# A change to a kernel

A Trainium2 kernel in raw Bass. Each change is traced through the code before it is run; then its result is given, and at the end why.

## The inputs

From the reference program:

~~~python
D_MODEL = 1024
BATCH = 1
SEQ = 512
DEPTH = 2
N_MIXERS = 2
HEAD_DIM = 128
N_MAIN_HEADS = 12
N_MEM_HEADS = 4
N_MEM = 256
INNER = (N_MAIN_HEADS + N_MEM_HEADS) * HEAD_DIM
MAIN_W = N_MAIN_HEADS * HEAD_DIM
MEM_W = N_MEM_HEADS * HEAD_DIM
RET_KEY_DIM = HEAD_DIM // 2
BLOCK_Q = 128
RET_CHUNK = 128
ROPE_BASE = 10000.0
EPS = 1e-6
NEG = -1e30
FOX_IN = 3 * MAIN_W + N_MAIN_HEADS + MEM_W + INNER
RET_IN = 2 * N_MAIN_HEADS * RET_KEY_DIM + MAIN_W + MEM_W + INNER
N_FOX = len(range(0, DEPTH, N_MIXERS))
N_RET = len(range(1, DEPTH, N_MIXERS))
DEPTH_2 = 1
GRID_W = 64
CTX_LEN = 256
D_HYENA = 512
D_GLA = D_MODEL - D_HYENA
GLA_HEADS = 4
GLA_DK = D_GLA // 2
GLA_DV = D_GLA
GLA_HEAD_DK = GLA_DK // GLA_HEADS
GLA_HEAD_DV = GLA_DV // GLA_HEADS
GATE_RANK = 16
GATE_NORMALIZER = 16.0
GLA_CHUNK = 64
SHORT_CONV = 3
FILTER_EMB = 33
FILTER_BANDS = (FILTER_EMB - 1) // 2
FILTER_HIDDEN = 64
FAST_DECAY_PCT = 0.3
SLOW_DECAY_PCT = 1.5
DECAY_TARGET = 1e-2
D_FF = 4 * D_MODEL
def setup_inputs(seed=0):
    out = dict(first_inputs(seed))
    for name, value in second_inputs(seed + 1).items():
        if name != "x":
            out[name + "_2"] = value
    return out
def setup_inputs(seed=0):
    import zlib
    import numpy as np
    out = dict(_drawn_inputs(seed))
    spreads = {}
    factors = {'mem_norm_g': 8.0,
     'ctx_2': 3.322,
     'c_ctx_2': 4.573,
     'conv_b_2': 4.389,
     'gk_w_fwd_2': 3.048,
     'gk_b_fwd_2': 8.0,
     'gk_w_bwd_2': 4.036,
     'gk_b_bwd_2': 8.0,
     'gla_norm_2': 8.0,
     'norm_mlp_2': 3.795}
    for name, (base, spread) in spreads.items():
        noise = np.random.default_rng([zlib.crc32(name.encode()), seed]).standard_normal(out[name].shape)
        drawn = base * np.exp(spread * noise) if base else spread * noise
        out[name] = __import__('jax').numpy.asarray(drawn.astype(out[name].dtype))
    for name, factor in factors.items():
        out[name] = (out[name] * factor).astype(out[name].dtype)
    return out
~~~

## The kernel

This version passes the check below. Parts that the changes do not touch are left out, as marked.

~~~python
import math
from contextlib import ExitStack
import numpy as np
import concourse.bass as bass
from concourse import mybir
ALU = mybir.AluOpType
ACT = mybir.ActivationFunctionType
AX = mybir.AxisListType
F32 = mybir.dt.float32
F32R = mybir.dt.float32r
BF16 = mybir.dt.bfloat16
U32 = mybir.dt.uint32
KB = 1024
BASE = 16640
NRAW, NW = 5, 3
T = 512
MAGIC = 12582912.0
TWO_PI_HI = 6.28125
TWO_PI_LO = 2.0 * math.pi - 6.28125
PI_BELOW = 3.1415925
PAR = {}
_at = 0
# ... lines 23 to 27 left out
NPAR = _at
class Count:
    def __init__(self, sem):
        self.sem, self.n = sem, 0
class Line:
    def __init__(self, count):
        self.count, self.work, self.seen = count, [], {}
    def wait(self, *marks):
        for c, v in marks:
            if self.seen.get(c, 0) < v:
                self.seen[c] = v
                self.work.append((None, c.sem, v))
    def quiet(self, f, *a, after=(), **k):
        self.wait(*after)
        self.work.append((f, a, k, None, 0))
    def do(self, f, *a, after=(), **k):
        self.wait(*after)
        self.count.n += 1
        self.work.append((f, a, k, self.count.sem, 1))
        return (self.count, self.count.n)
    def dma(self, f, dst, src, count, after=()):
        self.wait(*after)
        count.n += 16
        self.work.append((f, (dst, src), {}, count.sem, 16))
        return (count, count.n)
    def replay(self, eng):
        for w in self.work:
            if w[0] is None:
                eng.wait_ge(w[1], w[2])
            else:
                i = w[0](*w[1], **w[2])
                if w[3] is not None:
                    i.then_inc(w[3], w[4])
# ... lines 61 to 63 left out
    def __init__(self, ap):
        self.ap, self.free = ap, ()
def weight_plan():
    plan = []
    def pair(w, k0, k1, cols):
        for k in range(k0, k1, 4):
            plan.append(("w", w, k, cols))
    def ada(i):
        plan.append(("ada", i // 8, i % 8, None))
    left = list(range(47, -1, -1))
    for i in range(8):
        pair("kv%d" % (i // 4), 0, 8, (256 * (i % 4),))
    plan.append(("f", "fox", 0, None))
    for cols in [4620, 5132 + 1536, 4876, 5132 + 1792]:
        pair("fox", 0, 8, (cols,))
        ada(left.pop())
        ada(left.pop())
    for p in range(6):
        for cols in (1536 + 256 * p, 256 * p, 3072 + 256 * p, 5132 + 256 * p):
            pair("fox", 0, 8, (cols,))
            ada(left.pop())
            if p < 2:
                ada(left.pop())
    for n in range(4):
        for k in (12, 0, 4, 8):
            pair("out0", k, k + 4, (256 * n,))
            if left:
                ada(left.pop())
    for cols in [3072, 3584 + 1536, 3328, 3584 + 1792]:
        pair("ret", 0, 8, (cols,))
    for p in range(6):
        for cols in ((128 * p, 768 + 128 * p), (1536 + 256 * p,), (3584 + 256 * p,)):
            pair("ret", 0, 8, cols)
    for n in range(4):
        for k in (12, 0, 4, 8):
            pair("out1", k, k + 4, (256 * n,))
    for cols in (512, 1024, 768, 1280, 0, 256, 2560, 1536):
        pair("in2", 0, 8, (cols,))
    plan.append(("g", "in2", 0, None))
    for cols in (1792, 2048, 2304, 2816):
        pair("in2", 0, 8, (cols,))
    for n in range(4):
        pair("out2", 0, 8, (256 * n,))
    def up(g):
        for n in range(4):
            pair("up", 0, 8, (1024 * g + 256 * n,))
    def down(g):
        for n in range(4):
            pair("down", 8 * g, 8 * g + 8, (256 * n,))
    up(0)
    for g in range(1, 4):
        up(g)
        down(g - 1)
    down(3)
    return plan
def program(nc, a, out):
    with ExitStack() as stack:
        build(nc, a, out, stack)
def build(nc, a, out, stack):
    V, S, G, PE, SP = nc.vector, nc.scalar, nc.gpsimd, nc.tensor, nc.sync
    sems = []
    def count(name):
        c = Count(stack.enter_context(nc.semaphore(name)))
        sems.append(c)
        return c
    def at(name, shape, kb, dt=F32, extra=0):
        return nc.alloc_sbuf_tensor_at(name, shape, dt, offset=BASE + int(kb * KB) + extra)
    pe, dve, act, pool, sp = (Line(count("s_" + n)) for n in ("pe", "dve", "act", "pool", "sp"))
# ... lines 132 to 136 left out
    s_c = [count("s_c%d" % i) for i in range(12)]
    s_out = count("s_out")
    psum = stack.enter_context(nc.psum_tensor("banks", [128, 8, 512], F32))
# ... lines 140 to 142 left out
    X = at("X", [128, 8, T], 44)
    HH = at("HH", [128, 8, T], 60, F32R)
    HL = at("HL", [128, 8, T], 76, F32R)
    OH = at("OH", [128, 16, T], 92, F32R)
    OL = at("OL", [128, 16, T], 124, F32R)
# ... lines 148 to 161 left out
    eps, mod, modc = small["eps"], small["mod"], small["modc"]
    def P(name, i=0, n=1):
        o = PAR[name][0] + i
        return par[:, o:o + n]
    def copy(dst, src, after=()):
        return act.do(S.activation, dst, src, ACT.Copy, after=after)
    def copy_scaled(dst, src, scale, after=()):
        return act.do(S.activation, dst, src, ACT.Copy, scale=scale, after=after)
    def afn(dst, src, f, after=(), **k):
        return act.do(S.activation, dst, src, f, after=after, **k)
    def tt(dst, x, y, op, after=()):
        return dve.do(V.tensor_tensor, dst, x, y, op, after=after)
    def ts(dst, x, s1, s2, op0, op1=None, after=()):
        if op1 is None:
            return dve.do(V.tensor_scalar, dst, x, s1, None, op0, after=after)
        return dve.do(V.tensor_scalar, dst, x, s1, s2, op0, op1, after=after)
    def stt(dst, x, s, y, op0, op1, after=()):
        return dve.do(V.scalar_tensor_tensor, out=dst, in0=x, scalar=s, in1=y, op0=op0, op1=op1, after=after)
    def vcopy(dst, src, after=()):
        return dve.do(V.tensor_copy, dst, src, after=after)
    def mm(dst, w, x, start, stop, after=(), mark=False):
        f = pe.do if mark else pe.quiet
        return f(PE.matmul, dst, w, x, start=start, stop=stop, skip_group_check=True, after=after)
    def tr(dst, x, after=(), mark=False):
        f = pe.do if mark else pe.quiet
        return f(PE.transpose, dst, x, ident[:, :], after=after)
    bank = [Bank(psum[:, i, :]) for i in range(8)]
    lot = [0]
    def halves(t, h_dst, l_dst, after, bias=None):
        if bias is None:
            m = copy(h_dst, t, after=after)
            lot[0] += 1
            if lot[0] % 3:
                return pool.do(G.tensor_tensor, l_dst, t, h_dst.bitcast(F32), ALU.subtract, after=[m, *after])
            return tt(l_dst, t, h_dst.bitcast(F32), ALU.subtract, after=[m, *after])
        m = afn(h_dst, t, ACT.Identity, bias=bias, after=after)
        return stt(l_dst, t, bias, h_dst.bitcast(F32), ALU.add, ALU.subtract, after=[m, *after])
    plan = weight_plan()
    raw_free = [[] for _ in range(NRAW)]
    w_free = [[] for _ in range(NW)]
    landed, ready = {}, {}
    st = {"split": 0, "raw": 0, "take": 0, "nsplit": 0}
    later = []
    ada_acc = [at("ada0", [128, 1024], 140), at("ada1", [128, 1024], 144), at("ada2", [128, 1024], 201.5)]
    ada_mark, ada_free = [None, None, None], [[], [], []]
    silu_c = []
    def load_raw():
        i = st["raw"]
        if i >= len(plan):
            return
        st["raw"] += 1
        s = i % NRAW
        landed[i] = sp.dma(SP.dma_start, raw[:, s, :], a["wst"][i], s_raw[s], after=raw_free[s])
    def ada_reduce(which, dst, bias):
        def go():
            m = ada_mark[which]
            b = [bank[6], bank[7]]
            for h in range(2):
                for j in range(4):
                    k = tr(b[h].ap[:, 128 * j:128 * j + 128], ada_acc[which][:, 512 * h + 128 * j:512 * h + 128 * j + 128],
                           after=[m, *b[h].free], mark=(j == 3))
                r = dve.do(V.tensor_reduce, dst[:, 4 * h:4 * h + 4],
                           b[h].ap.rearrange("p (j q) -> p j q", j=4), AX.X, ALU.add, after=[k])
                b[h].free = [r]
            ada_free[which] = [k]
            ada_done.append(tt(dst, dst, bias, ALU.add, after=[r]))
# ... lines 228 to 260 left out
        m1 = copy(wh[:, q, :], raw[:, s, :], after=[m, *w_free[q]])
# ... lines 262 to 266 left out
    def take():
        u = st["take"]
        st["take"] += 1
        while st["nsplit"] <= u + 2 and split_next():
            pass
        while later and later[0][0] <= u:
            later.pop(0)[1]()
        return u % NW, ready[u]
    def release(q, m):
        w_free[q] = [m]
    def features(xh, xl, kts, n, first, last, after, banks, slot=None):
        q, m = slot or take()
        w = [wh[:, q, :].rearrange("p (k n) -> p k n", k=4), wl[:, q, :].rearrange("p (k n) -> p k n", k=4)]
# ... lines 280 to 291 left out
        if slot is None:
            release(q, e)
    def tokens(xh, xl, nt_tok, kh, after, banks, slot=None):
        q, m = slot or take()
        w = [wh[:, q, :].rearrange("p (k n) -> p k n", k=4), wl[:, q, :].rearrange("p (k n) -> p k n", k=4)]
# ... lines 297 to 308 left out
        return q, m, e
    def unit_f(xh, xl, n=T, after=(), banks=None):
        banks = banks or bank[0:2]
        for kh in range(2):
            features(xh, xl, range(4 * kh, 4 * kh + 4), n, kh == 0, kh == 1, after, banks)
    def unit_t(xh, xl, n=4, after=(), banks=None):
        banks = banks or bank[0:2]
        for kh in range(2):
            q, m, e = tokens(xh, xl, n, kh, after, banks)
            release(q, e)
    def take_128():
        q, m = take()
        w = [wh[:, q, :].rearrange("p (k n) -> p k n", k=8), wl[:, q, :].rearrange("p (k n) -> p k n", k=8)]
        return q, m, w
    def slot_128(q, m, w, xh, xl, n, after, b):
        for k in range(8):
            mm(b.ap[:, 0:n], w[0][:, k, :], xh[:, k, 0:n], k == 0, False, after=[m, after[k] if after else m, *b.free])
            mm(b.ap[:, 0:n], w[0][:, k, :], xl[:, k, 0:n], False, False)
            e = mm(b.ap[:, 0:n], w[1][:, k, :], xh[:, k, 0:n], False, k == 7, mark=(k == 7))
        b.done = e
        return e
    C0 = 167.5
    T1, T2 = at("T1", [128, T], C0 + 30), at("T2", [128, T], C0 + 32)
    R = at("R", [128, T], C0 + 38)
    ACC = at("ACC", [128, T], C0 + 24)
    ACC2 = at("ACC2", [128, T], C0 + 22)
    one = eps[:, 1:2]
    M = {}
    tfree = [[], []]
    turn = [0]
    def temp():
        turn[0] += 1
        i = turn[0] % 2
        return i, (T1, T2)[i], tfree[i]
    def add_square(t, n, first, after, acc=None, scale=1.0, name="acc"):
        acc = acc or ACC
        i, q, tf = temp()
        m = afn(q[:, 0:n], t, ACT.Square, after=[*after, *tf], scale=scale)
        if first:
            m = vcopy(acc[:, 0:n], q[:, 0:n], after=[m, *M.get(name + " free", [])])
        else:
            m = tt(acc[:, 0:n], acc[:, 0:n], q[:, 0:n], ALU.add, after=[m, M[name]])
        tfree[i] = [m]
        M[name] = m
    def rstd(src, after, n, dim, dst, dst_free, b):
        e = mm(b.ap[:, 0:n], ones[:, :], src, True, True, after=[*after, *b.free, M["cst"]], mark=True)
        m = afn(dst, b.ap[:, 0:n], ACT.Ln, after=[e, M["eps"], *dst_free], scale=1.0 / dim, bias=eps[:, 0:1])
        b.free = [m]
        return e, afn(dst, dst, ACT.Exp, after=[m], scale=-0.5)
    def acc_rstd(n, free=()):
        e, m = rstd(ACC[:, 0:n], [M["acc"]], n, 1024, R[:, 0:n], [*M.get("R free", []), *free], bank[6])
        M["acc free"] = [e]
        return m
    def normed(src, g, rm, n, xh, xl, after, bias=None, ks=range(8)):
        ms = []
        for k in ks:
            i, t, tf = temp()
            m = stt(t[:, 0:n], src[:, k, 0:n], g(k), R[:, 0:n], ALU.mult, ALU.mult, after=[rm, *tf, *after])
            h = halves(t[:, 0:n], xh[:, k, 0:n], xl[:, k, 0:n], [m, *after], None if bias is None else bias(k))
            tfree[i] = [h]
            ms.append(h)
        if ms:
            M["R free"] = [m]
        return Tiles(ms)
    MX = at("MX", [128, 8, 256], 148)
    MH, ML = at("MH", [128, 8, 256], 124, F32R), at("ML", [128, 8, 256], 132, F32R)
    maskf = at("maskf", [128, 128], 183.5)
    RM = at("RM", [128, 256], C0 + 8)
    m_par = sp.dma(SP.dma_start, par[:, :], a["par"], s_par)
    load_raw()
    m_mem = [sp.dma(SP.dma_start, MX[:, 4 * i:4 * i + 4, :], a["memT"][:, 4 * i:4 * i + 4, :], s_mem[i])
             for i in range(2)]
    load_raw()
    m_cst = sp.dma(SP.dma_start, ident[:, :], a["cst"][:, 0:128], s_c[0])
    m_cst = sp.dma(SP.dma_start, ones[:, :], a["cst"][:, 128:256], s_c[0])
    m_cst = sp.dma(SP.dma_start, maskf[:, :], a["cst"][:, 256:384], s_c[0])
    M["cst"], M["par"] = m_cst, m_par
    load_raw()
    m_x = sp.dma(SP.dma_start, X[:, :, :], a["xT"], s_x)
    for _ in range(NRAW - 3):
        load_raw()
    m = dve.do(V.memset, eps[:, 0:1], 1e-6)
    M["eps"] = dve.do(V.memset, one, 1.0)
    mem_h = Tiles()
    for k in range(8):
        m = copy_scaled(MH[:, k, :], MX[:, k, :], P("gm", k), [m_mem[k // 4], m_par])
        mem_h.append(stt(ML[:, k, :], MX[:, k, :], P("gm", k), MH[:, k, :].bitcast(F32), ALU.mult, ALU.subtract,
                         after=[m]))
        if k == 3:
            split_next()
    for k in range(8):
        add_square(MX[:, k, :], 256, k == 0, [m_mem[k // 4]])
    rcol = small["tq"]
    def mem_rstd():
        e, m = rstd(ACC[:, 0:256], [M["acc"]], 256, 1024, RM[:, :], [], bank[6])
        for t in range(2):
            e = mm(bank[7].ap[:, t:t + 1], ACC[:, 128 * t:128 * t + 128], ones[:, 0:1], t == 0, t == 1,
                   after=[*bank[7].free], mark=(t == 1))
        m2 = afn(rcol[:, 0:2], bank[7].ap[:, 0:2], ACT.Ln, after=[e], scale=1.0 / 1024, bias=eps[:, 0:1])
        bank[7].free = [m2]
        M["acc free"] = [e]
        return m, afn(rcol[:, 0:2], rcol[:, 0:2], ACT.Exp, after=[m2], scale=-0.5)
# ... lines 411 to 442 left out
    OFF = {0: 0, 1: T, 3: 896, 2: 1024}
    BK = {0: 2, 1: 3, 3: 3, 2: 4}
# ... lines 445 to 447 left out
    CB, CT = at("CB", [128, T], C0 + 26), at("CT", [128, T], C0 + 28)
    QSCALE = 1.0 / math.sqrt(128.0)
    mx, nmx, sm, rs = small["mx"], small["nmx"], small["sum"], small["rs"]
    def region(j):
        o = 0 if j != 3 else 384
        return bank[BK[j]], bank[BK[j]].ap[:, o:o + T - 128 * j]
    def gate_in(j, after, dst):
        i, t, tf = temp()
        m = afn(t[:, :], bank[j].ap, ACT.Tanh, after=[bank[j].done, *tf], scale=0.5)
        m = stt(dst, t[:, :], 1.0, bank[j].ap, ALU.add, ALU.mult, after=[m, *after])
        tfree[i] = [m]
        bank[j].free = [m]
        return m
    def store_v(after):
        es = []
        for t in range(2):
            dst, src = Vt[:, 2 * t:2 * t + 2, :], bank[t].ap.rearrange("p (t n) -> p t n", t=2)
            f = copy if t == 0 else vcopy
            es.append(f(dst, src, after=[bank[t].done, *after]))
            bank[t].free = [es[-1]]
        M["v"] = es
    def attend(h, v, b):
        for j in range(4):
            o = OFF[j]
            n = T - 128 * j
            e = mm(b.ap[:, 128 * j:T], v(j), PT[:, o:o + n], j == 0, j == 3,
                   after=[M["pt", j], *M["v"], *b.free], mark=(j == 3))
        M["o", h] = M["pt read"] = e
        M["v read"] = e
    def finish(tile, gate, gm, e, b):
        i, t, tf = temp()
        m = stt(t[:, :], b.ap, 0.5, gate, ALU.mult, ALU.mult, after=[e, *gm, *tf])
        b.free = [m]
        h = halves(t[:, :], OH[:, tile, :], OL[:, tile, :], [m])
        tfree[i] = [h]
        M["oh", tile] = h
        M["z read"] = m
# ... lines 485 to 507 left out
    def mem_turn(h):
        S4 = Sm.rearrange("p (i m) -> p i m", i=4)
        for j in range(2):
            b = bank[(4, 7)[j]]
            for i in range(4):
                e = tr(b.ap[:, 128 * i:128 * i + 128], S4[:, i, 128 * j:128 * j + 128],
                       after=[M["s"], *b.free], mark=(i == 3))
            M["pt", j] = (copy, vcopy)[j](PT[:, T * j:T * j + T], b.ap, after=[e, *M.get("pt readers", [])])
            b.free = [M["pt", j]]
        M["s read"] = [e]
    def mem_attend(l, h):
        b = bank[5]
        for j in range(2):
            e = mm(b.ap, vm[l][:, j, 128 * h:128 * h + 128], PT[:, T * j:T * j + T], j == 0, j == 1,
                   after=[M["pt", j], *b.free], mark=(j == 1))
        M["pt readers"] = [e]
        finish(12 + h, Zt[:, h % 2, :], [M["z", h % 2]], e, b)
    def project_out(l, steps):
        for n in range(4):
# ... lines 527 to 531 left out
            for j in range(2):
# ... lines 533 to 537 left out
                if l == 1:
                    add_square(X[:, t, :], T, t == 0, [m, *M["pt readers"]], ACC2, P("gf", t), "acc2")
    def store_q(j, scale, after):
        b = bank[j]
        M["q", j] = afn(Qt[:, j, :], b.ap, ACT.Copy, after=[b.done, *after], scale=scale)
        b.free = [M["q", j]]
# ... lines 544 to 572 left out
    bank[0].free = [m2]
# ... lines 574 to 586 left out
    bank[6].free = [M["cq"]]
# ... lines 588 to 594 left out
        bank[7].free = [cb]
# ... lines 596 to 604 left out
        free = {2: [], 3: [], 4: []}
# ... lines 606 to 624 left out
    BK_Q = {3: 2, 2: 3, 0: 3, 1: 4}
    OFF_Q = {3: 0, 2: 0, 0: 384, 1: 0}
    OFF_S = {3: 0, 2: T, 0: 896, 1: 1024}
# ... lines 628 to 641 left out
    def main_attend(h, b):
        attend(h, lambda j: Vt[:, j, 128 * (h % 2):128 * (h % 2) + 128], b)
        M["pt readers"] = [M["pt read"]]
    def fox_attend(h):
        main_attend(h, bank[5])
        finish(h, Zt[:, h % 2, :], [M["z", h % 2]], M["o", h], bank[5])
# ... lines 648 to 674 left out
    M["R free"] = [M["v read"], *M["R free"]]
    def next_h(g, bias=None, extra=()):
        rm = acc_rstd(T)
        return normed(X, g, rm, T, HH, HL, [M["x", 7], M["pe"], *extra], bias)
    M["pe"] = bank[1].done
    hs = next_h(lambda k: P("g1", k))
    QA, QB, KR = at("QA", [128, T], C0), at("QB", [128, T], C0 + 2), at("KR", [128, T], C0 + 4)
    QX, KX = at("QX", [128, T], C0 + 6), at("KX", [128, T], C0 + 16)
    QS, KS_ = at("QS", [128, T], C0 + 18), at("KSw", [128, T], C0 + 26)
    DT = [at("D%d" % i, [128, T], C0 + 34 + 2 * i) for i in range(2)]
    SQ = at("SQ", [128, T], C0 + 28)
    COS, SIN = at("COS", [128, T], 144), at("SIN", [128, T], 146)
# ... lines 687 to 690 left out
    def load_d(h):
        if h < 12:
            M["d"][h] = sp.dma(SP.dma_start, DT[h % 2][:, :], a["dec"][h], s_d[h % 2], after=d_free[h % 2])
# ... lines 694 to 704 left out
        bank[0].free, bank[1].free = [mq], [mk]
# ... lines 706 to 711 left out
        i, t, tf = temp()
        m1 = tt(t[:, :], QX[:, :], COS[:, :], ALU.mult, after=[mq, m_cos, *tf])
# ... lines 714 to 716 left out
        tfree[i] = [M["q"]]
        M["qx free"] = [M["q"]]
        i, t, tf = temp()
        m1 = tt(t[:, :], KX[:, :], COS[:, :], ALU.mult, after=[mk, *tf])
        m2 = tt(KS_[:, :], KS_[:, :], SIN[:, :], ALU.mult, after=[sk])
        M["k"] = tt(KR[:, :], t[:, :], KS_[:, :], ALU.add, after=[m1, m2])
        tfree[i] = [M["k"]]
# ... lines 724 to 742 left out
    def ret_attend(h):
        b = bank[(5, 7)[h % 2]]
        main_attend(h, b)
        M["sq"] = afn(SQ[:, :], b.ap, ACT.Square, after=[M["o", h], *M.get("sq free", [M["pe"]])])
    def ret_norm(h):
        e, m = rstd(SQ[:, :], [M["sq"]], T, 128, R[:, :], M["R free"], bank[6])
        M["sq free"] = [e]
        m = tt(R[:, :], R[:, :], Zt[:, h % 2, :], ALU.mult, after=[m, M["z", h % 2]])
        finish(h, R[:, :], [m], m, bank[(5, 7)[h % 2]])
        M["R free"] = [M["z read"]]
# ... lines 753 to 771 left out
    UR, US = at("UR", [128, 4, T], C0), at("US", [128, 4, T], C0 + 8)
    FW = at("FW", [128, 3, 128], C0 + 18)
    FO, FH, EN = at("FO", [128, 1024], 156), at("FH", [128, T], 160), at("EN", [128, T], 162)
    FA, FZ, DEL = at("FA", [128, T], C0 + 26), at("FZ", [128, T], C0 + 34), at("DEL", [128, T], C0 + 36)
# ... lines 776 to 782 left out
    W = FZ
    def filter_layer(l):
        e = mm(bank[2].ap, FW[:, l, :], fs["src"][:, :], True, True, after=[fs["m"], *bank[2].free], mark=True)
        m = ts(FH[:, :], bank[2].ap, P("fb", l), P("fr"), ALU.add, ALU.mult, after=[e, *loads])
        bank[2].free = [m]
        m2 = ts(FA[:, :], FH[:, :], 0.5 / math.pi, MAGIC, ALU.mult, ALU.add, after=[m])
        m2 = ts(FA[:, :], FA[:, :], MAGIC, None, ALU.subtract, after=[m2])
        m = stt(FH[:, :], FA[:, :], -TWO_PI_HI, FH[:, :], ALU.mult, ALU.add, after=[m2])
        m = stt(FH[:, :], FA[:, :], -TWO_PI_LO, FH[:, :], ALU.mult, ALU.add, after=[m])
        m = ts(FH[:, :], FH[:, :], PI_BELOW, -PI_BELOW, ALU.min, ALU.max, after=[m])
        fs["m"] = afn(FH[:, :], FH[:, :], ACT.Sin, after=[m])
        fs["src"], fs["w"] = FH, [e]
    def filter_taps(t):
        es = [mm(bank[2 + d].ap, FH[:, 128 * t:128 * t + 128], FO[:, T * d:T * d + T], True, True,
                 after=[fs["m"], m_fo, *bank[2 + d].free], mark=True) for d in range(2)]
        m_w = afn(W[:, :], DEL[:, :], ACT.Exp, after=[m_fo, *fs["w"]], scale=P("nt", t))
        m0 = tt(FA[:, :], bank[2].ap, W[:, :], ALU.mult, after=[es[0], m_w, *fs["hp"][-1:]])
        m1 = tt(A1[:, :], bank[3].ap, W[:, :], ALU.mult, after=[es[1], m_w])
        bank[2].free, bank[3].free = [m0], [m1]
# ... lines 802 to 817 left out
    def filter_norm():
        for c in range(4):
            e = mm(bank[4].ap[:, c:c + 1], EN[:, 128 * c:128 * c + 128], ones[:, 0:1], c == 0, c == 3,
                   after=[M["en"], *bank[4].free], mark=(c == 3))
        m = afn(chs, bank[4].ap[:, 0:4], ACT.Ln, after=[e], bias=eps[:, 0:1])
        bank[4].free = [m]
        m = afn(chs, chs, ACT.Exp, after=[m], scale=-0.5)
        M["chs"] = ts(chs, chs, 4.0 / 1024.0, None, ALU.mult, after=[m])
        fs["en"] = e
    steps = {(0, 0): [lambda: ret_attend(11)], (0, 2): [lambda: ret_norm(11)], (3, 1): [filter_norm]}
    for i, at_step in enumerate(((1, 0), (1, 1), (1, 2))):
        steps[at_step] = [lambda i=i: filter_layer(i)]
    for i, at_step in enumerate(((2, 0), (2, 1), (2, 2), (3, 0))):
        steps[at_step] = [lambda i=i: filter_taps(i)]
    project_out(1, steps)
    m_hp, en_read = fs["hp"], fs["en"]
    PEL = bank[1].done
    FT, IT = at("FT", [128, 4, 2, 256], 124), at("IT", [128, 2, 2, T], 132)
    KS = at("KS", [128, 8, T], 140)
    UT = at("UT", [128, 4, T], 156)
    UK = at("UK", [128, 4, T], C0 + 16)
    X1 = at("X1", [128, 2, T], C0 + 26)
    m_ft = sp.dma(SP.dma_start, FT[:, :, :, :], a["dft"], s_c[5], after=[PEL])
    m_it = sp.dma(SP.dma_start, IT[:, :, :, :], a["idft"], s_c[10])
    gx, gxc, gx2 = small["gx"], small["gxc"], small["gx2"]
    stt(gx[:, :], mod[:, 8:16], 1.0, P("gmix", 0, 8), ALU.add, ALU.mult, after=ada_done)
    stt(gx2[:, :], mod[:, 32:40], 1.0, P("gmlp", 0, 8), ALU.add, ALU.mult)
    M["gx"] = stt(gxc[:, :], modc[:, 8:16], 1.0, P("gmix", 0, 8), ALU.add, ALU.mult)
    e2 = mm(bank[7].ap, ones[:, :], ACC2[:, :], True, True, after=[M["acc2"], *bank[7].free], mark=True)
    rm = acc_rstd(T)
    i, t, tf = temp()
    m = tt(t[:, :], R[:, :], R[:, :], ALU.mult, after=[rm, *tf])
    m = tt(t[:, :], bank[7].ap, t[:, :], ALU.mult, after=[m, e2])
    bank[7].free, tfree[i] = [m], [m]
    R2 = at("R2", [128, T], C0 + 20)
    m = afn(R2[:, :], t[:, :], ACT.Ln, after=[m], scale=1.0 / 1024, bias=eps[:, 0:1])
    tfree[i] = [m]
    rm2 = afn(R2[:, :], R2[:, :], ACT.Exp, after=[m], scale=-0.5)
    x_h = Tiles()
    for k in range(8):
        M["x", k] = stt(X[:, k, :], X[:, k, :], P("gf", k), R[:, :], ALU.mult, ALU.mult, after=[rm, M["x", 7]])
        i, t, tf = temp()
        m = stt(t[:, :], X[:, k, :], gx[:, k:k + 1], R2[:, :], ALU.mult, ALU.mult, after=[rm2, *tf, M["x", k], M["gx"]])
        h = halves(t[:, :], HH[:, k, :], HL[:, k, :], [m, PEL], mod[:, k:k + 1])
        tfree[i] = [h]
        x_h.append(h)
    M["R free"], r2_read = [M["x", 7]], m
    def phases(x_cos, x_sin, ft, after, banks):
        es = []
        for n, (x, cs, k0) in enumerate(((x_cos, 0, 0), (x_cos, 0, 2), (x_sin, 1, 0), (x_sin, 1, 2))):
            b = banks[n]
            for k in (k0, k0 + 1):
                e = mm(b.ap, FT[:, k, cs, 128 * ft:128 * ft + 128], x[:, k, :], k == k0, k == k0 + 1,
                       after=[m_ft, *after, *b.free], mark=(k == k0 + 1))
            es.append(e)
        return es
    for ft in range(2):
        banks = bank[2:6] if ft == 0 else [bank[0], bank[1], bank[6], bank[7]]
        es = phases(UR, US, ft, [m_hp[-1]], banks)
        for n in range(4):
            m = (copy, vcopy)[n % 2](KS[:, 4 * ft + n, :], banks[n].ap, after=[es[n], PEL])
            banks[n].free = [m]
            M["k", ft, n] = m
    for k in range(2):
        e = mm(bank[2].ap[0:1, :], FT[:, k, 1, 0:1], UR[:, k, :], k == 0, k == 1, after=[*bank[2].free], mark=(k == 1))
    M["k", 0, 2] = vcopy(KS[0:1, 2, :], bank[2].ap[0:1, :], after=[e, M["k", 0, 2]])
    bank[2].free = [M["k", 0, 2]]
    k_done = e
    def conv(j, c, dst, after):
        b3, d3 = (v.rearrange("p (r w) -> p r w", w=64) for v in (bank[j].ap, dst))
        m = afn(dst, bank[j].ap, ACT.Identity, after=[bank[j].done, *after], scale=P("cw", 12 + c), bias=P("cb", c))
        m = stt(d3[:, :, 1:64], b3[:, :, 0:63], P("cw", c), d3[:, :, 1:64], ALU.mult, ALU.add, after=[m])
        m = stt(d3[:, :, 0:63], b3[:, :, 1:64], P("cw", 24 + c), d3[:, :, 0:63], ALU.mult, ALU.add, after=[m])
        bank[j].free = [m]
        return m
    for half in range(2):
        unit_f(HH, HL, T, x_h)
        x1 = [conv(j, 4 + 2 * half + j, X1[:, j, :], [M["acc free"][0], m_hp[-1], k_done, e2]) for j in range(2)]
        unit_f(HH, HL)
        for j in range(2):
            c = 2 * half + j
            i, t, tf = temp()
            m = conv(j, 8 + c, t[:, :], tf)
            m = tt(UT[:, c, :], t[:, :], X1[:, j, :], ALU.mult, after=[m, x1[j], en_read])
            tfree[i] = [m]
            b = bank[2 + c]
            for k in range(4):
                ut = UT[:, c, :].rearrange("p (n two) -> p two n", two=2)[:, k // 2, 128 * (k % 2):128 * (k % 2) + 128]
                e = tr(b.ap[:, 128 * k:128 * k + 128], ut, after=[m, *b.free], mark=(k == 3))
            M["uk", c] = (copy, vcopy)[j](UK[:, :, 128 * c:128 * c + 128], b.ap.rearrange("p (k q) -> p k q", k=4),
                                          after=[e, k_done, r2_read])
            b.free = [M["uk", c]]
    us = [M["uk", c] for c in range(4)]
    Y = at("Y", [128, 8, T], C0)
    TM = [at("TM%d" % n, [128, T], C0 + o) for n, o in enumerate((26, 28, 34, 36))]
    tm_free, tm_turn = [[m], [m], [m_hp[-1]], [m_hp[-1]]], [0]
    def times(b, k, after, dst=None):
        if dst is not None:
            return None, dst, tt(dst, b.ap, k, ALU.mult, after=after)
        tm_turn[0] += 1
        n = tm_turn[0] % 4
        return n, TM[n][:, :], tt(TM[n][:, :], b.ap, k, ALU.mult, after=[*after, *tm_free[n]])
    def product(ft, banks, es):
        ec, oc, ez, oz = zip(banks, es)
        kec, koc, kez, koz = (KS[:, 4 * ft + n, :] for n in range(4))
        ks = [M["k", ft, n] for n in range(4)]
        for n, op, parts in ((2, ALU.add, ((ec, kez), (ez, kec), (oc, koz), (oz, koc))),
                             (3, ALU.add, ((ec, koz), (ez, koc), (oc, kez), (oz, kec))),
                             (0, ALU.subtract, ((ec, kec), (oc, koc), (ez, kez), (oz, koz))),
                             (1, ALU.subtract, ((ec, koc), (oc, kec), (ez, koz), (oz, kez)))):
            y = Y[:, 4 * ft + n, :]
            _, _, m0 = times(parts[0][0][0], parts[0][1], [parts[0][0][1], *ks, k_done], y)
            n1, t1, m1 = times(parts[1][0][0], parts[1][1], [parts[1][0][1]])
            m0 = tt(y, y, t1, ALU.add, after=[m0, m1])
            tm_free[n1] = [m0]
            n2, t2, m2 = times(parts[2][0][0], parts[2][1], [parts[2][0][1]])
            n3, t3, m3 = times(parts[3][0][0], parts[3][1], [parts[3][0][1]])
            if ft == 0 and n == 0:
                m3 = tt(Y[0:1, 2, :], t2[0:1, :], t3[0:1, :], ALU.subtract, after=[m3, m2, M["y", 0, 2]])
                M["y", 0, 2] = m3
            m3 = tt(t2, t2, t3, ALU.add, after=[m2, m3])
            if ft == 0 and n == 1:
                m3 = M["y", 0, 3] = vcopy(Y[0:1, 3, :], t2[0:1, :], after=[m3, M["y", 0, 3]])
            if ft == 0 and n < 2:
                m3 = dve.do(V.memset, t2[0:1, :], 0.0, after=[m3])
            tm_free[n3] = [m3]
            m = pool.do(G.tensor_tensor, y, y, t2, op, after=[m3, m0])
            tm_free[n2] = [m]
            M["y", ft, n] = m
        for b in banks:
            b.free = [m2, m3]
    banks = [bank[2:6], [bank[6], bank[7], bank[2], bank[3]]]
    es = [None, None]
    es[0] = phases(UK, UK, 0, us, banks[0])
    product(0, banks[0], es[0])
    es[1] = phases(UK, UK, 1, us, banks[1])
    product(1, banks[1], es[1])
    uk_read = es[1][3]
    x0 = []
    for half in range(2):
        bb = bank[0:2] if half == 0 else bank[4:6]
        unit_f(HH, HL, banks=bb)
        for j in range(2):
            x0.append(conv(4 * half + j, 2 * half + j, UK[:, 2 * half + j, :], [uk_read]))
    YH, YL = at("YH", [128, 8, T], 92, F32R), at("YL", [128, 8, T], 108, F32R)
    for c in range(4):
        b = bank[(2, 3, 6, 7)[c]]
        for par_ in range(2):
            for cs in range(2):
                for ft in range(2):
                    last = par_ == 1 and cs == 1 and ft == 1
                    e = mm(b.ap[:, 256 * par_:256 * par_ + 256], Y[:, 4 * ft + 2 * cs + par_, 128 * c:128 * c + 128],
                           IT[:, ft, cs, 256 * par_:256 * par_ + 256], par_ + cs + ft == 0, last,
                           after=[M["y", ft, 2 * cs + par_], m_it, *b.free], mark=last)
        i, t, tf = temp()
        m1 = afn(t[:, :].rearrange("p (n two) -> p two n", two=2), b.ap.rearrange("p (two n) -> p two n", two=2),
                 ACT.Copy, after=[e, M["chs"], *tf], scale=chs[:, c:c + 1])
        b.free = [m1]
        m1 = stt(t[:, :], UT[:, c, :], P("hb", c), t[:, :], ALU.mult, ALU.add, after=[m1])
        m1 = tt(t[:, :], t[:, :], UK[:, c, :], ALU.mult, after=[m1, *x0])
        tfree[i] = [halves(t[:, :], YH[:, c, :], YL[:, c, :], [m1])]
        M["yh", c] = tfree[i][0]
    inv_done, x0_read = e, m1
    CX = at("CX", [128, 8, 256], 140)
    CH, CL = at("CH", [128, 8, 256], 124, F32R), at("CL", [128, 8, 256], 132, F32R)
    m_cx = sp.dma(SP.dma_start, CX[:, :, :], a["ctxT"], s_c[7], after=[inv_done])
    qT, kT = at("qT", [128, 2, T], 140), at("kT", [128, 2, T], 144)
    KK, VV = at("KK", [128, 4, 256], 148), at("VV", [128, 4, T], 152)
    GR, GW = at("GR", [128, T], 160), at("GW", [128, 2, 256], 162)
    OG, LG = at("OG", [128, 4, T], C0), at("LG", [128, 2, 4, 256], C0 + 8)
    KC, VC = at("KC", [128, 2, 256], C0 + 16), at("VC", [128, 2, T], C0 + 18)
    LC, GC = at("LC", [128, 2, 2, 256], C0 + 22), at("GC", [128, 256], C0 + 26)
    MS = at("MS", [128, 6, 128], C0 + 34)
    unit_f(HH, HL)
    for j in range(2):
        M["og", j] = gate_in(j, [inv_done], OG[:, j, :])
    for k in range(8):
        add_square(CX[:, k, :], 256, k == 0, [m_cx, x0_read])
    rm = acc_rstd(256)
    c_h = normed(CX, lambda k: gxc[:, k:k + 1], rm, 256, CH, CL, [inv_done, M["gx"]], lambda k: modc[:, k:k + 1])
    cx_read = M["R free"][0]
    wide = [x0_read, cx_read, M["acc free"][0]]
    m_gw = sp.dma(SP.dma_start, GW[:, :, :], a["gkw"], s_c[8], after=wide)
    m_ms = sp.dma(SP.dma_start, MS[:, :, :], a["masks"], s_c[9])
    unit_f(HH, HL)
    for j in range(2):
        m = act.do(S.activation, qT[:, j, :], bank[j].ap, ACT.Copy, scale=0.125, after=[bank[j].done, cx_read])
        bank[j].free = [m]
        M["qT", j] = m
    q, m, w = take_128()
    slot_128(q, m, w, HH, HL, T, (), bank[0])
    e = slot_128(q, m, w, CH, CL, 256, c_h, bank[1])
    release(q, e)
    m = copy(GR[:, :], bank[0].ap, after=[bank[0].done, *wide])
    bank[0].free = [m]
    g1 = dve.do(V.memset, GR[32:33, :], 1.0, after=[m])
    m = copy(GC[:, :], bank[1].ap[:, 0:256], after=[e])
    bank[1].free = [m]
    g2 = dve.do(V.memset, GC[32:33, :], 1.0, after=[m])
    def log_gates(b, src, t0, d, dst, ready):
        for t in range(2):
            e = mm(b.ap[:, 256 * t:256 * t + 256], src[:, 128 * (t0 + t):128 * (t0 + t) + 128], GW[:, d, :], t == 0, t == 1,
                   after=[ready, m_gw, *b.free], mark=(t == 1))
        i, t, tf = temp()
        m = afn(t[:, :], b.ap, ACT.Abs, after=[e, *tf])
        m = afn(t[:, :], t[:, :], ACT.Exp, after=[m], scale=-1.0)
        m = afn(t[:, :], t[:, :], ACT.Ln, after=[m], bias=one)
        m = stt(dst, b.ap, 0.0, t[:, :], ALU.min, ALU.subtract, after=[m, *wide])
        tfree[i] = [m]
        b.free = [m]
        return m
# ... lines 1029 to 1032 left out
    def both(kh, fm, b_ctx):
        q, m = take()
        if fm:
            features(HH, HL, range(4 * kh, 4 * kh + 4), T, kh == 0, kh == 1, (), bank[0:2], (q, m))
        else:
            tokens(HH, HL, 4, kh, (), bank[0:2], (q, m))
        _, _, e = tokens(CH, CL, 2, kh, c_h, [b_ctx], (q, m))
        release(q, e)
# ... lines 1041 to 1044 left out
        bank[j].free = [M["kT", j]]
    M["kc"] = copy(KC[:, :, :], bank[4].ap.rearrange("p (t n) -> p t n", t=2), after=[bank[4].done, *wide])
    bank[4].free = [M["kc"]]
    for half in range(2):
# ... lines 1049 to 1056 left out
        bank[4].free = [M["vc", half]]
# ... lines 1058 to 1071 left out
    QG = [[at("QG%d%d" % (d, h), [128, T], 60 + 4 * d + 2 * h) for h in range(2)] for d in range(2)]
    KI = [at("KI%d" % d, [128, T], 68 + 2 * d) for d in range(2)]
    KE = [[at("KE%d%d" % (d, h), [128, 4, 128], 72 + 4 * d + 2 * h) for h in range(2)] for d in range(2)]
    EP = [at("EP%d" % d, [128, T], 80 + 2 * d) for d in range(2)]
    AT = [at("AT%d" % d, [128, T], 84 + 2 * d) for d in range(2)]
    KEC = at("KEC", [128, 2, 128], 88)
    EM = [at("EM%d" % n, [128, T], o) for n, o in enumerate((89, 160, 162))]
    em_free, em_turn = [[h_dead], [M["lg"]], [M["lg"]]], [0]
    SS = [at("SS%d" % d, [128, 8, 256], 124 + 8 * d) for d in range(2)]
# ... lines 1081 to 1094 left out
    def em():
        em_turn[0] += 1
        n = em_turn[0] % 3
        return n, EM[n], em_free[n]
# ... lines 1099 to 1104 left out
        m1 = afn(EP[d][:, :], b.ap, ACT.Exp, after=[e, *qg_free[d]], scale=0.0625)
        n, x, xf = em()
        m2 = afn(x[:, :], b.ap, ACT.Exp, after=[e, *xf], scale=-0.0625)
        b.free = [m2]
# ... lines 1109 to 1121 left out
        b.free = [m2]
# ... lines 1123 to 1144 left out
        b.free = [M["ss", d]]
    def gla_step(i, d, n):
        c = n if d == 0 else 7 - n
        b = bank[6 + d]
        e = mm(b.ap[:, 0:256], KE[d][c % 2][:, c // 2, :], VV[:, c // 2, 256 * i:256 * i + 256], True, True,
               after=[M["ke", d], *vs, *b.free], mark=True)
        last = 64 * c + (63 if d == 0 else 0)
        M["ss", d] = stt(SS[d][:, n + 1, :], SS[d][:, n, :], EP[d][:, last:last + 1], b.ap[:, 0:256],
                         ALU.mult, ALU.add, after=[e, M["ss", d], M["ep", d]])
        b.free = [M["ss", d]]
    def gla_scores(h):
        for d in range(2):
            b = bank[2 + d]
            for t in range(4):
                c = slice(128 * t, 128 * t + 128)
                e = mm(b.ap[:, c], KI[d][:, c], QG[d][h][:, c], t == 0, t == 3,
                       after=[M["qk", d], *b.free], mark=(t == 3))
            mask = MS[:, d:d + 1, :].bitcast(U32).to_broadcast([128, 4, 128])
            m = dve.do(V.copy_predicated, AT[d][:, :].rearrange("p (t n) -> p t n", t=4), mask,
                       b.ap.rearrange("p (t n) -> p t n", t=4), after=[e, *at_free[d]])
            b.free = [m]
            M["at", d] = m
# ... lines 1167 to 1180 left out
        it, t, tf = temp()
# ... lines 1182 to 1187 left out
        e2, m = rstd(t[:, :], [m], T, 128, R[:, :], M["R free"], bank[6 + h])
        m = stt(R[:, :], R[:, :], P("gn"), OG[:, head, :], ALU.mult, ALU.mult, after=[m, M["og", head]])
        tfree[it] = [e2]
        it, t, tf = temp()
        m = stt(t[:, :], b.ap, 0.5, R[:, :], ALU.mult, ALU.mult, after=[m, *tf])
        b.free = [m]
        M["R free"] = [m]
        M["yh", 4 + head] = halves(t[:, :], YH[:, 4 + head, :], YL[:, 4 + head, :], [m])
        tfree[it] = [M["yh", 4 + head]]
# ... lines 1197 to 1228 left out
    rm = acc_rstd(T)
    x_h = normed(X, lambda k: gx2[:, k:k + 1], rm, T, HH, HL, [M["x", 7], y_dead], lambda k: mod[:, 24 + k:25 + k])
    FHI = [at("FHI%d" % g, [128, 8, T], 92 + 32 * g, F32R) for g in range(2)]
    FLO = [at("FLO%d" % g, [128, 8, T], 108 + 32 * g, F32R) for g in range(2)]
    f_free = [[y_dead], [y_dead]]
    def up(g):
        for n in range(4):
            unit_f(HH, HL, T, x_h)
            for j in range(2):
                i, t, tf = temp()
                m = afn(t[:, :], bank[j].ap, ACT.Relu, after=[bank[j].done, *tf])
                bank[j].free = [m]
                m = tt(t[:, :], t[:, :], t[:, :], ALU.mult, after=[m])
                k = 2 * n + j
                M["f", g, k] = halves(t[:, :], FHI[g % 2][:, k, :], FLO[g % 2][:, k, :], [m, *f_free[g % 2]])
                tfree[i] = [M["f", g, k]]
# ... lines 1245 to 1263 left out
    rm = acc_rstd(T)
    for k in range(8):
        m = stt(X[:, k, :], X[:, k, :], P("gfin", k), R[:, :], ALU.mult, ALU.mult, after=[rm, M["x", 7]])
        stored = sp.dma(SP.dma_start, out[:, k, :], X[:, k, :], s_out, after=[m])
    sp.wait(stored)
    with nc.Block() as block:
        @block.tensor
        def _(eng):
            pe.replay(eng)
        @block.vector
        def _(eng):
            dve.replay(eng)
        @block.scalar
        def _(eng):
            act.replay(eng)
        @block.gpsimd
        def _(eng):
            pool.replay(eng)
        @block.sync
        def _(eng):
            sp.replay(eng)
def constants():
# ... lines 1286 to 1316 left out
    fz = np.concatenate([z, np.tile(delta[None], (128, 1))], 1)
# ... lines 1318 to 1323 left out
    def feats(v, w=None):
        v = v.reshape(-1)
        w = w or v.size // 128
        o = np.zeros((128 * w,), v.dtype)
        o[:v.size] = v
        return o.reshape(w, 128).T
    f32 = np.float32
    par = np.zeros((128, NPAR), f32)
    def put(name, v):
        o, w = PAR[name]
        par[:v.shape[0], o:o + v.shape[1]] = v
# ... lines 1335 to 1362 left out
    def turned(v):
        return np.ascontiguousarray(v[0].T.reshape(8, 128, -1).transpose(1, 0, 2))
# ... lines 1365 to 1377 left out
def kernel(**inputs):
    import concourse.bacc as bacc
    from concourse.bass_utils import run_bass_kernel_spmd
    nc = bacc.Bacc("TRN2", target_bir_lowering=False, num_devices=1)
    arrays = layout(inputs)
    aps = {k: nc.dram_tensor(k + "_dram", v.shape, mybir.dt.from_np(v.dtype), kind="ExternalInput").ap()
           for k, v in arrays.items()}
    out = nc.dram_tensor("out_dram", (128, 8, T), F32, kind="ExternalOutput").ap()
    program(nc, aps, out)
    r = run_bass_kernel_spmd(nc, [{k + "_dram": v for k, v in arrays.items()}], core_ids=[0])
    y = r.results[0]["out_dram"]
    return np.ascontiguousarray(y.transpose(2, 1, 0).reshape(1, T, 1024))
~~~

## The check

Each version is built for the chip and then run in the instruction-level simulator with its race detector on. The run must end, and the outputs must be finite and agree with the reference within bounds. A version can fail by a data race, a semaphore race, a deadlock, NaN or inf, wrong values, a read of memory that it has not written, or a refusal by the build. The simulator fills memory that was never written with NaN and refuses most reads of bytes that still belong to an earlier tile.

## Change 1, to the kernel above

~~~diff
--- before.py
+++ after.py
@@ -188,14 +188,18 @@
     bank = [Bank(psum[:, i, :]) for i in range(8)]
     lot = [0]
     def halves(t, h_dst, l_dst, after, bias=None):
+        return low_half(t, h_dst, l_dst, high_half(t, h_dst, after, bias), after, bias)
+    def high_half(t, h_dst, after, bias=None):
         if bias is None:
-            m = copy(h_dst, t, after=after)
-            lot[0] += 1
-            if lot[0] % 3:
-                return pool.do(G.tensor_tensor, l_dst, t, h_dst.bitcast(F32), ALU.subtract, after=[m, *after])
-            return tt(l_dst, t, h_dst.bitcast(F32), ALU.subtract, after=[m, *after])
-        m = afn(h_dst, t, ACT.Identity, bias=bias, after=after)
-        return stt(l_dst, t, bias, h_dst.bitcast(F32), ALU.add, ALU.subtract, after=[m, *after])
+            return copy(h_dst, t, after=after)
+        return afn(h_dst, t, ACT.Identity, bias=bias, after=after)
+    def low_half(t, h_dst, l_dst, m, after, bias=None):
+        if bias is not None:
+            return stt(l_dst, t, bias, h_dst.bitcast(F32), ALU.add, ALU.subtract, after=[m, *after])
+        lot[0] += 1
+        if lot[0] % 3:
+            return pool.do(G.tensor_tensor, l_dst, t, h_dst.bitcast(F32), ALU.subtract, after=[m, *after])
+        return tt(l_dst, t, h_dst.bitcast(F32), ALU.subtract, after=[m, *after])
     plan = weight_plan()
     raw_free = [[] for _ in range(NRAW)]
     w_free = [[] for _ in range(NW)]
@@ -359,17 +363,26 @@
         e, m = rstd(ACC[:, 0:n], [M["acc"]], n, 1024, R[:, 0:n], [*M.get("R free", []), *free], bank[6])
         M["acc free"] = [e]
         return m
-    def normed(src, g, rm, n, xh, xl, after, bias=None, ks=range(8)):
-        ms = []
+    def normed(src, g, rm, n, xh, xl, after, bias=None, ks=range(8), before=None, scale=None):
+        scale = scale or R
+        ms, low = Tiles(), []
+        def finish_low():
+            i, *a = low.pop()
+            ms.append(low_half(*a))
+            tfree[i] = [ms[-1]]
         for k in ks:
+            mb = [before(k)] if before else []
             i, t, tf = temp()
-            m = stt(t[:, 0:n], src[:, k, 0:n], g(k), R[:, 0:n], ALU.mult, ALU.mult, after=[rm, *tf, *after])
-            h = halves(t[:, 0:n], xh[:, k, 0:n], xl[:, k, 0:n], [m, *after], None if bias is None else bias(k))
-            tfree[i] = [h]
-            ms.append(h)
-        if ms:
+            m = stt(t[:, 0:n], src[:, k, 0:n], g(k), scale[:, 0:n], ALU.mult, ALU.mult, after=[rm, *tf, *after, *mb])
+            b = None if bias is None else bias(k)
+            mh = high_half(t[:, 0:n], xh[:, k, 0:n], [m, *after], b)
+            if low:
+                finish_low()
+            low.append((i, t[:, 0:n], xh[:, k, 0:n], xl[:, k, 0:n], mh, [m, *after], b))
+        if low:
+            finish_low()
             M["R free"] = [m]
-        return Tiles(ms)
+        return ms
     MX = at("MX", [128, 8, 256], 148)
     MH, ML = at("MH", [128, 8, 256], 124, F32R), at("ML", [128, 8, 256], 132, F32R)
     maskf = at("maskf", [128, 128], 183.5)
@@ -853,15 +866,13 @@
     m = afn(R2[:, :], t[:, :], ACT.Ln, after=[m], scale=1.0 / 1024, bias=eps[:, 0:1])
     tfree[i] = [m]
     rm2 = afn(R2[:, :], R2[:, :], ACT.Exp, after=[m], scale=-0.5)
-    x_h = Tiles()
-    for k in range(8):
-        M["x", k] = stt(X[:, k, :], X[:, k, :], P("gf", k), R[:, :], ALU.mult, ALU.mult, after=[rm, M["x", 7]])
-        i, t, tf = temp()
-        m = stt(t[:, :], X[:, k, :], gx[:, k:k + 1], R2[:, :], ALU.mult, ALU.mult, after=[rm2, *tf, M["x", k], M["gx"]])
-        h = halves(t[:, :], HH[:, k, :], HL[:, k, :], [m, PEL], mod[:, k:k + 1])
-        tfree[i] = [h]
-        x_h.append(h)
-    M["R free"], r2_read = [M["x", 7]], m
+    def final_norm(k):
+        M["x", k] = stt(X[:, k, :], X[:, k, :], P("gf", k), R[:, :], ALU.mult, ALU.mult, after=[rm, x_done])
+        return M["x", k]
+    x_done = M["x", 7]
+    x_h = normed(X, lambda k: gx[:, k:k + 1], rm2, T, HH, HL, [PEL, M["gx"]], lambda k: mod[:, k:k + 1],
+                 before=final_norm, scale=R2)
+    r2_read = M["R free"][0]
     def phases(x_cos, x_sin, ft, after, banks):
         es = []
         for n, (x, cs, k0) in enumerate(((x_cos, 0, 0), (x_cos, 0, 2), (x_sin, 1, 0), (x_sin, 1, 2))):
@@ -890,9 +901,23 @@
         m = stt(d3[:, :, 0:63], b3[:, :, 1:64], P("cw", 24 + c), d3[:, :, 0:63], ALU.mult, ALU.add, after=[m])
         bank[j].free = [m]
         return m
+    X0 = at("X0", [128, 4, T], 100)
+    def turn_u(c, m):
+        b = bank[2 + c]
+        for k in range(4):
+            ut = UT[:, c, :].rearrange("p (n two) -> p two n", two=2)[:, k // 2, 128 * (k % 2):128 * (k % 2) + 128]
+            e = tr(b.ap[:, 128 * k:128 * k + 128], ut, after=[m, *b.free], mark=(k == 3))
+        M["uk", c] = (copy, vcopy)[c % 2](UK[:, :, 128 * c:128 * c + 128], b.ap.rearrange("p (k q) -> p k q", k=4),
+                                          after=[e, k_done, r2_read])
+        b.free = [M["uk", c]]
+    x0, turns = [], []
     for half in range(2):
         unit_f(HH, HL, T, x_h)
         x1 = [conv(j, 4 + 2 * half + j, X1[:, j, :], [M["acc free"][0], m_hp[-1], k_done, e2]) for j in range(2)]
+        if half:
+            for f in turns:
+                f()
+        turns = []
         unit_f(HH, HL)
         for j in range(2):
             c = 2 * half + j
@@ -900,17 +925,15 @@
             m = conv(j, 8 + c, t[:, :], tf)
             m = tt(UT[:, c, :], t[:, :], X1[:, j, :], ALU.mult, after=[m, x1[j], en_read])
             tfree[i] = [m]
-            b = bank[2 + c]
-            for k in range(4):
-                ut = UT[:, c, :].rearrange("p (n two) -> p two n", two=2)[:, k // 2, 128 * (k % 2):128 * (k % 2) + 128]
-                e = tr(b.ap[:, 128 * k:128 * k + 128], ut, after=[m, *b.free], mark=(k == 3))
-            M["uk", c] = (copy, vcopy)[j](UK[:, :, 128 * c:128 * c + 128], b.ap.rearrange("p (k q) -> p k q", k=4),
-                                          after=[e, k_done, r2_read])
-            b.free = [M["uk", c]]
+            turns.append(lambda c=c, m=m: turn_u(c, m))
+    unit_f(HH, HL)
+    for f in turns:
+        f()
+    x0 += [conv(j, j, X0[:, j, :], [PEL]) for j in range(2)]
     us = [M["uk", c] for c in range(4)]
     Y = at("Y", [128, 8, T], C0)
-    TM = [at("TM%d" % n, [128, T], C0 + o) for n, o in enumerate((26, 28, 34, 36))]
-    tm_free, tm_turn = [[m], [m], [m_hp[-1]], [m_hp[-1]]], [0]
+    TM = [at("TM%d" % n, [128, T], 116 + 2 * n) for n in range(4)]
+    tm_free, tm_turn = [[PEL], [PEL], [PEL], [PEL]], [0]
     def times(b, k, after, dst=None):
         if dst is not None:
             return None, dst, tt(dst, b.ap, k, ALU.mult, after=after)
@@ -946,22 +969,22 @@
             M["y", ft, n] = m
         for b in banks:
             b.free = [m2, m3]
-    banks = [bank[2:6], [bank[6], bank[7], bank[2], bank[3]]]
-    es = [None, None]
-    es[0] = phases(UK, UK, 0, us, banks[0])
-    product(0, banks[0], es[0])
-    es[1] = phases(UK, UK, 1, us, banks[1])
-    product(1, banks[1], es[1])
-    uk_read = es[1][3]
-    x0 = []
-    for half in range(2):
-        bb = bank[0:2] if half == 0 else bank[4:6]
-        unit_f(HH, HL, banks=bb)
-        for j in range(2):
-            x0.append(conv(4 * half + j, 2 * half + j, UK[:, 2 * half + j, :], [uk_read]))
+    banks = [[bank[6], bank[7], bank[2], bank[3]], [bank[4], bank[5], bank[6], bank[7]]]
+    es = phases(UK, UK, 0, us, banks[0])
+    product(0, banks[0], es)
+    unit_f(HH, HL)
+    x0 += [conv(j, 2 + j, X0[:, 2 + j, :], [PEL]) for j in range(2)]
+    es = phases(UK, UK, 1, us, banks[1])
+    product(1, banks[1], es)
+    og_banks = bank[2:4]
+    unit_f(HH, HL, banks=og_banks)
+    CX = at("CX", [128, 8, 256], 140)
+    m_cx = sp.dma(SP.dma_start, CX[:, :, :], a["ctxT"], s_c[7], after=[M["y", ft, n] for ft in range(2) for n in range(4)])
+    for k in range(8):
+        add_square(CX[:, k, :], 256, k == 0, [m_cx])
     YH, YL = at("YH", [128, 8, T], 92, F32R), at("YL", [128, 8, T], 108, F32R)
     for c in range(4):
-        b = bank[(2, 3, 6, 7)[c]]
+        b = bank[4 + c]
         for par_ in range(2):
             for cs in range(2):
                 for ft in range(2):
@@ -974,13 +997,11 @@
                  ACT.Copy, after=[e, M["chs"], *tf], scale=chs[:, c:c + 1])
         b.free = [m1]
         m1 = stt(t[:, :], UT[:, c, :], P("hb", c), t[:, :], ALU.mult, ALU.add, after=[m1])
-        m1 = tt(t[:, :], t[:, :], UK[:, c, :], ALU.mult, after=[m1, *x0])
+        m1 = tt(t[:, :], t[:, :], X0[:, c, :], ALU.mult, after=[m1, *x0])
         tfree[i] = [halves(t[:, :], YH[:, c, :], YL[:, c, :], [m1])]
         M["yh", c] = tfree[i][0]
     inv_done, x0_read = e, m1
-    CX = at("CX", [128, 8, 256], 140)
     CH, CL = at("CH", [128, 8, 256], 124, F32R), at("CL", [128, 8, 256], 132, F32R)
-    m_cx = sp.dma(SP.dma_start, CX[:, :, :], a["ctxT"], s_c[7], after=[inv_done])
     qT, kT = at("qT", [128, 2, T], 140), at("kT", [128, 2, T], 144)
     KK, VV = at("KK", [128, 4, 256], 148), at("VV", [128, 4, T], 152)
     GR, GW = at("GR", [128, T], 160), at("GW", [128, 2, 256], 162)
@@ -988,11 +1009,8 @@
     KC, VC = at("KC", [128, 2, 256], C0 + 16), at("VC", [128, 2, T], C0 + 18)
     LC, GC = at("LC", [128, 2, 2, 256], C0 + 22), at("GC", [128, 256], C0 + 26)
     MS = at("MS", [128, 6, 128], C0 + 34)
-    unit_f(HH, HL)
     for j in range(2):
-        M["og", j] = gate_in(j, [inv_done], OG[:, j, :])
-    for k in range(8):
-        add_square(CX[:, k, :], 256, k == 0, [m_cx, x0_read])
+        M["og", j] = gate_in(2 + j, [inv_done], OG[:, j, :])
     rm = acc_rstd(256)
     c_h = normed(CX, lambda k: gxc[:, k:k + 1], rm, 256, CH, CL, [inv_done, M["gx"]], lambda k: modc[:, k:k + 1])
     cx_read = M["R free"][0]
~~~

### Trace

1. The diff, in order.
 - `halves` becomes `high_half` plus `low_half`; `lot` is counted in the low part.
 - `normed` gains `before` and `scale`, and delays each low half by one tile. It touches T1/T2, `tfree` and `M["R free"]`.
 - The hand-written loop that forms `x_h` becomes `normed(... before=final_norm, scale=R2)`.
 - `X0` is added at 100 KB. `turn_u` holds the transposes, collected in `turns` and run one unit later, on banks 2 to 5.
 - A third `unit_f` plus `conv` fills `X0[:, 0:2]`.
 - `TM` moves to 116..124 KB and `tm_free` starts at PEL.
 - Phases and products use banks 6,7,2,3 and then 4,5,6,7. The second x0 unit sits between them, and the OG unit goes to banks 2,3.
 - The CX DMA and its squares move ahead of the inverse transform, which uses banks 4..7 and reads `X0`.
 - `gate_in` reads banks 2 and 3.

2. `halves`. The high half is issued first and its mark is passed as `m`. `low_half` waits `[m, *after]`. Both bias cases keep their operands and engines, so the split is equivalent.

3. `normed`, delayed low half. Does tile k overwrite a temp whose low half is still to be issued? At k=0, temp a is taken and low(0) is queued. At k=1, temp b is taken, high(1) is issued, and `finish_low` issues low(0) and sets `tfree[a]`. At k=2, temp a is taken with `tf` = low(0). At k=7, the temp of k=5 is taken, and low(5) was issued at k=6. After the loop low(7) is issued. The low half waits on the high one, so `tfree` covers both reads. The DVE order stt(k), low(k-1) makes stt(k) wait only on low(k-2), which is earlier, so there is no cycle. The tuple unpacks to `low_half(t, h, l, mh, after, b)`. The `Tiles` body is not printed, but `Tiles()` and `append` were already used.

4. `final_norm`. `rm` and `x_done` are bound before the call. Each tile's stt waits `mb`. The last `m` follows `final_norm(7)` by a wait, so `M["R free"] = [m]` covers both R and R2, and `r2_read` is the last R2 read.

5. Weight order. The plan lists columns 512, 1024, 768, 1280, 0, 256, 2560, 1536. The new units run x1, v, x1, v, x0 first half, x0 second half, OG, q. The match is exact, and the `conv` indices j and 2+j match columns 0 and 256.

6. New memory. `X0` is 8 KB at 100..108 and `TM` is four 2 KB tiles at 116..124, both inside old OH (92..124). They wait PEL, the last output-projection matmul. YH[:, 0:4] is 92..100 and YL[:, 0:4] is 108..116, so the inverse loop touches neither. YH and YL tiles 4..7 are written later, behind DVE marks that follow the last `X0` read and behind the chain through the products. These writes are ordered.

7. CX at 140..148 over KS (140..156). Its DMA waits all `M["y", ft, n]`. Each came from pool behind `[m3, m0]`, or from a later DVE mark that waited on that pool mark, so every KS read is finished. SP issues this DMA after the loads for the units ahead of it, so no cycle appears. ACC is at C0+24..26, clear of UK (ends C0+24), and `M["acc free"]` is waited.

8. Banks. Phases 0 use banks 6,7 (freed by the KS copies) and 2,3 (freed by `turn_u(0)` and `turn_u(1)`). Phases 1 use 4,5 (freed by `turn_u(2)` and `turn_u(3)`) and 6,7 (freed by product 0). OG goes in 2,3 after product 0 and stays there until `gate_in`. The inverse transform uses 4..7 after product 1. None clash.

9. The moved transposes also removed PE waits. In the old loop, `tr(... after=[m, *b.free])` with `m = tt(UT[:, c, :], t, X1[:, j, :], ...)` stood on the PE line before the second half's `unit_f`. What depended on it? `X1` has only two tiles, [128, 2, T], and the second half writes both again: `conv(j, 4 + 2*half + j, X1[:, j, :], [M["acc free"][0], m_hp[-1], k_done, e2])`. The first instruction of `conv` is an ACT `afn` into `dst`, and none of the listed marks is the first half's `tt`.

10. Running it by hand, half 0. DVE order after the v unit: the stt pair for j=0 (the last one is `bank[0].free`), `tt(UT[:, 0])` reading X1[:, 0], the stt pair for j=1 (the last one, D, is `bank[1].free`), then `tt(UT[:, 1])` reading X1[:, 1], which is D+1. `turns` only stores the closures.

11. Half 1, x1 unit. PE waits `bank[0].free` and `bank[1].free`, thus at most D from these. For j=0 the tt is D-2 or earlier, below D. `features` is partly left out, but `unit_f` passes over both banks at kh=0 and ends each at kh=1, so `bank[0].done` implies D and X1[:, 0] is safe. For j=1 the ACT write into X1[:, 1] waits `bank[1].done`, which carries D, not D+1.

12. Could another wait carry D+1? The slot marks: `take()` splits up to u+2, so slots u and u+1 of this unit were split during the v unit, before the convs, and their marks are below D. Slots u+2 and u+3 are split now, but PE waits on them only in the next unit. The visible split copy on ACT waits `[m, *w_free[q]]`; `w_free` is a PE mark of an earlier unit. The rest of `split_next` is left out, and the plan has no ada entries here. `x_h` marks are old. The conv of j=0 puts only its `afn` on ACT. The `turns` of half 0 run after both x1 convs. In the old order the transpose for c=1 made PE wait D+1 before these matmuls, and this was the cover.

13. So the ACT write of X1[:, 1] in half 1 and the DVE read of X1[:, 1] by `tt(UT[:, 1])` in half 0 are unordered. The Trainium skill's overview page ("The Big Picture") says that engines run independently and synchronize only through semaphores. A unit of matmuls makes the overlap unlikely in time, but no semaphore orders it.

14. Other deferred items: `turn_u` waits its own `m`, `k_done` and `r2_read`; UT tiles are distinct per c; temps are guarded by `tfree`. The OG writes wait `inv_done`, which follows all Y reads.

15. Weighing: memory moves, banks, weight order and the CX load close. The lost order on X1[:, 1] stays open on every schedule as a missing edge, and a race detector should name it. Values would probably be right in time. The remaining doubt is an unseen wait in `split_next` or `features`. The forecast is a data race on X1.

Verdict before the run: it fails with a data race (chance of passing: 14 in 100).

### Result

The version failed with a data race.

~~~text
RaceCondition: Single-core race (core 0)
WRITE(X1_128) without proper synchronization with prior op READ(X1_128) which is DVE instruction #766, but this WRITE is only synchronized with DVE instructions through #765.
Prior Instruction I-10143 : DVE TensorTensor wait:S[s_dve]>=765 out=[dt.float32@UT_126_set+512:[[2048, 128], [1, 512]]] in=[dt.float32@T2_84_set:[[512, 128], [1, 512]], dt.float32@X1_128_set+512:[[1024, 128], [1, 512]]] op=AluOpType.mult  update:S[s_dve]++1
Current Instruction I-12015 : ACT Activation wait:S[s_pe]>=649 out=[dt.float32@X1_128_set+512:[[1024, 128], [1, 512]]] in=[dt.float32@banks_set+512:[[4096, 128], [1, 512]], dt.float32@par_65_set+147:[[182, 128], [1, 1]], dt.float32@par_65_set+123:[[182, 128], [1, 1]], 0] func=ActivationFunctionType.Identity  update:S[s_act]++1
~~~

## Trying a fix

Steps 9 to 13 of the trace found this fault. DVE instruction #766 is the half-0 `tt` reading `X1[:, 1, :]`; I-12015, the half-1 `conv` write, waits only for `s_pe` 649, which carries DVE through #765. The repair must give that write the `tt` mark.

~~~diff
--- before.py
+++ after.py
@@ -912,7 +912,9 @@
         b.free = [M["uk", c]]
     x0, turns = [], []
+    x1_free = [[], []]
     for half in range(2):
         unit_f(HH, HL, T, x_h)
-        x1 = [conv(j, 4 + 2 * half + j, X1[:, j, :], [M["acc free"][0], m_hp[-1], k_done, e2]) for j in range(2)]
+        x1 = [conv(j, 4 + 2 * half + j, X1[:, j, :], [M["acc free"][0], m_hp[-1], k_done, e2, *x1_free[j]])
+              for j in range(2)]
         if half:
             for f in turns:
@@ -926,4 +928,5 @@
             m = tt(UT[:, c, :], t[:, :], X1[:, j, :], ALU.mult, after=[m, x1[j], en_read])
             tfree[i] = [m]
+            x1_free[j] = [m]
             turns.append(lambda c=c, m=m: turn_u(c, m))
     unit_f(HH, HL)
~~~

Each half-1 ACT write into `X1` now waits for the `tt` that read the same tile in half 0. That `tt` is issued earlier and depends only on half-0 work, so the wait closes no cycle, and no memory or bank is added. The deferred transposes stay deferred. The remaining risk is a second race hidden by the first, in the moved `TM`, `X0` or `CX` ranges; the printed waits appear to cover them. Chance of passing: 89 in 100.

The patched version passed the check.

The pass confirms that the missing edge was the fault and that no second race lay behind it in the simulator; the patched version was not run on a chip. The patch cures the fault and keeps the deferred transposes, giving up only the ACT write's freedom to start before the `tt` ends. For j=0 the wait repeats existing order. The forecast's "depends only on half-0 work" is false: the `tt` also waits for `en_read`, a mark of the earlier `filter_norm`. A four-tile `X1` would also serve, given space.

## Why change 1 failed

A buffer's next writer on another engine must be ordered after its last reader, in this kernel by a wait for the reader's mark or through a chain of waits that carries it. The rule rests on the Trainium skill's overview, "The Big Picture": engines synchronize only through semaphores. Before the change, the c=1 transposes protected the tile, since PE waited for the reader's mark ahead of the second half's matmuls. A chip has the same missing order. A unit of matmuls lies before the write, so corruption is unlikely, but nothing excludes it (not run).

The trace in hindsight. The forecast was right. Steps 9 to 11 and the count in step 12 decided it: the deferred transposes took away the PE wait, and the cover ends one short of the read. One clause of step 12 is false: it calls `w_free` a PE mark of an earlier unit. With `NW` = 3, the split for u+3 reuses the buffer of u, which the first `features` call of this same unit has just released. That mark carries D at most, so the count stands. Step 11's "D-2 or earlier" for j=0 is exactly D-2, 763. Steps 11 and 12 rested partly on the left-out `features` and `split_next`, and step 3 on the unprinted body of `Tiles`. The result settles that no unseen wait covers D+1. The patched version, with only the `x1_free` waits added, supports the closings in steps 3 to 8 and 14 as far as the simulator checks.

To carry over. When work that waited for a reader's mark is deferred past the next write of a reused buffer, follow the writer's remaining waits to an exact count: a bank's free mark taken just before the read does not cover the read.
